# A change to a kernel

A Trainium2 kernel in raw Bass. Each change is traced through the code before it is run; then its result is given, and at the end why.

## The inputs

From the reference program:

~~~python
D_MODEL = 1024
BATCH = 1
SEQ = 512
DEPTH = 2
GRID_W = 64
CTX_LEN = 256
EPS = 1e-6
NEG = -1e30
Q_BLOCK = 128
ROPE_DIM = 64
ROPE_THETA = 10000.0
A_HEADS = 8
A_KV_HEADS = 2
A_HEAD_DIM = ROPE_DIM
A_WINDOW = 128
B_HEADS = 4
B_HEAD_DIM = ROPE_DIM
C_HEADS = 4
C_Q_RANK = 256
C_KV_RANK = 128
C_NOPE_DIM = 128
C_ROPE_DIM = ROPE_DIM
C_V_DIM = 128
D_HEADS = 8
D_HEAD_DIM = 64
D_WIN_ROWS = 8
D_WIN_COLS = 16
MIX_EVEN = A_HEADS * A_HEAD_DIM + B_HEADS * 2 * B_HEAD_DIM
MIX_ODD = C_HEADS * C_V_DIM + D_HEADS * D_HEAD_DIM
EVEN_SPLITS = (A_HEADS * A_HEAD_DIM, A_KV_HEADS * A_HEAD_DIM, A_KV_HEADS * A_HEAD_DIM, B_HEADS * 2 * B_HEAD_DIM, B_HEADS * 2 * B_HEAD_DIM, B_HEADS * 2 * B_HEAD_DIM, MIX_EVEN)
ODD_SPLITS = (C_Q_RANK, C_KV_RANK, C_ROPE_DIM, D_HEADS * D_HEAD_DIM, D_HEADS * D_HEAD_DIM, D_HEADS * D_HEAD_DIM, MIX_ODD)
IN_EVEN = sum(EVEN_SPLITS)
IN_ODD = sum(ODD_SPLITS)
HEAD_DIM = 64
LRU_WIDTH = 512
LRU_BLOCKS = 8
LRU_BLOCK = LRU_WIDTH // LRU_BLOCKS
def setup_inputs(seed=0):
    out = dict(first_inputs(seed))
    for name, value in second_inputs(seed + 1).items():
        if name != "x":
            out[name + "_2"] = value
    return out
def setup_inputs(seed=0):
    import zlib
    import numpy as np
    out = dict(_drawn_inputs(seed))
    spreads = {}
    factors = {'ev_norm_g': 6.452,
     'ev_b_ada': 2.707,
     'ev_a_sink': 8.0,
     'ev_b_lambda': 8.0,
     'ev_b_subln_g': 7.434,
     'od_norm_g': 8.0,
     'od_b_ada': 4.064,
     'od_c_q_norm_g': 8.0,
     'od_c_kv_norm_g': 8.0,
     'od_d_rpb': 8.0,
     'l0_norm_mix_2': 3.319,
     'l0_norm_ffn_2': 4.245,
     'l0_mod_b_2': 3.597,
     'l0_conv_b_2': 8.0,
     'l0_lru_ba_2': 8.0,
     'l0_lru_bx_2': 8.0,
     'l0_cmp_pe_k_2': 8.0,
     'l0_cmp_w1_k_2': 4.308,
     'l0_cmp_w2_k_2': 4.307,
     'l1_norm_mix_2': 5.349,
     'l1_norm_ffn_2': 4.345,
     'l1_mod_b_2': 5.687}
    for name, (base, spread) in spreads.items():
        noise = np.random.default_rng([zlib.crc32(name.encode()), seed]).standard_normal(out[name].shape)
        drawn = base * np.exp(spread * noise) if base else spread * noise
        out[name] = jnp.asarray(drawn.astype(out[name].dtype))
    for name, factor in factors.items():
        out[name] = (out[name] * factor).astype(out[name].dtype)
    return out
~~~

## The kernel

This version passes the check below. Parts that the changes do not touch are left out, as marked.

~~~python
from contextlib import ExitStack
import numpy as np
import concourse.bass as bass
from concourse import mybir
F32 = mybir.dt.float32
F32R = mybir.dt.float32r
ALU = mybir.AluOpType
ACT = mybir.ActivationFunctionType
AXX = mybir.AxisListType.X
NEG = -1e30
LOW = -3e38
EPS = 1e-6
LAM_INIT = 0.2
# ... lines 14 to 19 stand in the diff
def _vec_layout():
    at = 0
    for name, n in (("c", 8), ("cc", 8), ("c2", 8), ("ev_g", 8), ("od_g", 8), ("l0m_g", 8), ("l0f_g", 8),
                    ("l1m_g", 8), ("l1f_g", 8), ("subln", 1), ("cq_g", 2), ("ckv_g", 1), ("conv_w", 16),
                    ("conv_b", 4), ("ba", 4), ("bx", 4), ("lam", 4), ("ev_b", 16),
# ... lines 25 to 29 left out
C_ID, C_ONE, C_COS, C_SIN, C_MA, C_CMP, C_DM, C_ROT, C_VALID = 0, 128, 256, 768, 1280, 1920, 2044, 2108, 2236
NCONST = 2237
# ... lines 32 to 35 left out
        self.at = {}
class Stream:
    def __init__(self, eng):
        self.eng = eng
        self.met = {}
        self.last = None
    def wait_ge(self, signal, event):
        if self.eng is None:
            return
        value = event if isinstance(event, int) else signal.at[event]
        if self.met.get(id(signal), 0) < value:
            self.met[id(signal)] = value
            self.eng.wait_ge(signal.sem, value)
    def then_inc(self, signal, event=None, by=1):
        signal.n += by
        if event is not None:
            signal.at[event] = signal.n
        if self.eng is not None:
            self.last.then_inc(signal.sem, by)
        return signal.n
    def matmul(self, out, lhsT, rhs, start, stop):
        if self.eng is not None:
            self.last = self.eng.matmul(out, lhsT, rhs, start=start, stop=stop, skip_group_check=True)
        return self
# ... lines 60 to 63 left out
    def activation(self, out, in_, func, bias=0.0, scale=1.0, accum=None):
        if self.eng is not None and accum is None:
            self.last = self.eng.activation(out, in_, func, bias=bias, scale=scale)
        elif self.eng is not None:
            self.last = self.eng.activation(out, in_, func, bias=bias, scale=scale, accum_out=accum)
        return self
    def tensor_tensor(self, out, a, b, op):
        if self.eng is not None:
            self.last = self.eng.tensor_tensor(out, a, b, op)
        return self
    def tensor_scalar(self, out, a, s1, s2, op0, op1=None):
        if self.eng is not None and op1 is None:
            self.last = self.eng.tensor_scalar(out, a, s1, None, op0)
        elif self.eng is not None:
            self.last = self.eng.tensor_scalar(out, a, s1, s2, op0, op1)
        return self
    def scalar_tensor_tensor(self, out, a, s, b, op0, op1):
        if self.eng is not None:
            self.last = self.eng.scalar_tensor_tensor(out=out, in0=a, scalar=s, in1=b, op0=op0, op1=op1)
        return self
    def tensor_copy(self, out, a):
        if self.eng is not None:
            self.last = self.eng.tensor_copy(out, a)
        return self
    def memset(self, out, value):
        if self.eng is not None:
            self.last = self.eng.memset(out, value)
        return self
# ... lines 92 to 117 left out
    def dma_start(self, out, in_):
        if self.eng is not None:
            self.last = self.eng.dma_start(out, in_)
        return self
# ... lines 122 to 153 left out
def _ada_steps():
    loads, steps, after = [], [], {}
    i = 0
    for st, (w, c0, cds, g) in STAGES.items():
        for grp in range(6):
# ... lines 159 to 165 stand in the diff
            if st == "od" and kind == 2:
                cds = ("c",)
            rows = [n if len(cds) > 1 else grp % 2 for n in range(len(cds))]
            for j in range(2):
                for kh in range(2):
                    steps.append(("chunk", st, grp, kind, cds, rows, j, kh, i))
# ... lines 172 to 176 left out
ADA_LOADS, ADA_STEPS, ADA_AFTER = _ada_steps()
# ... lines 178 to 188 left out
def program(nc, A, out_d):
    ctx = ExitStack()
    with ctx:
        def sb(name, n):
            return ctx.enter_context(nc.sbuf_tensor(name, [128, n], F32))
        def signal(name):
            return Signal(ctx.enter_context(nc.semaphore(name)))
# ... lines 196 to 200 left out
        H, Hr = sb2("H", 6144)
        GB, GBr = sb2("GB", 6144 + 9984)
        RING, RINGr = sb2("RING", NRING * 2048)
        ADA = sb("ADA", NADA * 1024)
        WK, WKr = sb2("WK", 7680)
        ACC = sb("ACC", 1024)
        GATE = sb("GATE", 2048)
        CN = sb("CN", NCONST)
        VC = sb("VC", NVEC)
        SM = sb("SM", 344)
        EXQ = sb("EXQ", 960)
        PS = ctx.enter_context(nc.psum_tensor("PS", [128, 4096], F32))
        pe_product, pe_turned, pe_scores, pe_flipped, pe_attended = (
            signal(n) for n in ("pe_product", "pe_turned", "pe_scores", "pe_flipped", "pe_attended"))
        act_value, act_exp = signal("act_value"), signal("act_exp")
        dve_value, dve_mod, dve_max, dve_probs = (
            signal(n) for n in ("dve_value", "dve_mod", "dve_max", "dve_probs"))
        pool_value = signal("pool_value")
        of_pe = (pe_product, pe_turned, pe_scores, pe_flipped, pe_attended)
# ... lines 220 to 226 stand in the diff
        bias_in = [signal("bias_in0"), signal("bias_in1")]
# ... lines 228 to 234 stand in the diff
            for s in signals:
                s.at["end", stage] = s.n
        def since(e, stage):
            for s in (*of_pe, *of_act, *of_dve, *of_pool):
                e.wait_ge(s, ("end", stage))
        sm_at = [0]
        def small(n):
            a = sm_at[0]
            sm_at[0] += n
            assert sm_at[0] <= 344
            return SM[:, a:a + n]
        def vec(name, i=0, n=1):
            a, m = VEC[name]
            assert i + n <= m
            return VC[:, a + i:a + i + n]
        ident = CN[:, C_ID:C_ID + 128]
        ones = CN[:, C_ONE:C_ONE + 128]
        cosT = CN[:, C_COS:C_COS + 512]
        sinT = CN[:, C_SIN:C_SIN + 512]
        maskA = CN[:, C_MA:C_MA + 640]
# ... lines 255 to 260 stand in the diff
        for st in STAGES:
            for cd in STAGES[st][2]:
                shiftv[st, cd], scalev[st, cd] = small(8), small(8)
        mhalf = small(4)
        ssq, rsq = small(6), small(6)
        sms = [small(12) for _ in range(4)]
        lamn = small(1)
        l2 = small(2)
# ... lines 269 to 275 stand in the diff
        m8 = {n: small(8) for n in range(1, 4)}
        def brow(ap, n):
            return bass.AP(tensor=ap.tensor, offset=0, ap=[[0, 128], [1, n]])
        def Xt(t, a=0, b=1024):
            return X[:, t * 1024 + a:t * 1024 + b]
# ... lines 281 to 284 left out
        def Hh(st, k, a=0, b=512):
            s = 768 if wide(st) else 512
            return Hr[:, k * s + a:k * s + b]
        def Hl(st, k, a=0, b=512, h=Hr, x=Xr, g=GBr, w=WKr):
            if wide(st):
                return g[:, 10752 + k * 768 + a:10752 + k * 768 + b] if k < 7 else w[:, 6144 + a:6144 + b]
            if k < 4:
                return h[:, 4096 + k * 512 + a:4096 + k * 512 + b]
            return x[:, 2048 + k * 512 + a:2048 + k * 512 + b]
        def Hl_plain(st, k, a=0, b=512):
            return Hl(st, k, a, b, H, X, GB, WK)
        def Gt(k, a=0, b=768):
            return GB[:, k * 768 + a:k * 768 + b]
        def Bg(a, b):
            return GB[:, 6144 + a:6144 + b]
        def bank(i, a=0, b=512):
            return PS[:, i * 512 + a:i * 512 + b]
        def half(ap, h):
# ... lines 303 to 309 stand in the diff
        def ring_view(i, k):
            s, n = i % NRING, PLAN[i][2]
            return RING[:, s * 2048:s * 2048 + n].rearrange("p (k n) -> p k n", k=k)
# ... lines 313 to 333 left out
        def split_weights(i, k):
            v = split_views(i)
            kh = k // 2
# ... lines 337 to 369 left out
        def units_a():
            units = []
            for t in range(4):
# ... lines 373 to 390 left out
                for n in range(2):
                    pv = [(h, z * 128, 128, Bg(va + (4 + z) * 128 + h * 64, va + (4 + z) * 128 + h * 64 + 64),
                           half(bank(6, n * 128, n * 128 + 128), h)) for h in range(2) for z in range(2)]
                    units.append(dict(
# ... lines 395 to 397 left out
                        first=True, last=True, done=(t, 512, 768) if n == 1 else None))
# ... lines 399 to 577 left out
        def tensor(pe):
# ... lines 579 to 581 left out
            def next_bank(event, by):
                turn["at"] += 1
                b = turn["set"][turn["at"] % len(turn["set"])]
                take_bank(b, by)
                where[event] = b
                return b
            def take_bank(b, by):
                for s, event in emptied[b]:
                    pe.wait_ge(s, event)
                emptied[b] = by
            def ada(n):
                for _ in range(n):
                    if cur.i == len(ADA_STEPS) or not ada_step():
                        break
            def ada_until(i):
                while cur.i < i:
                    ada_step()
            def ada_step():
                what, st, grp, kind, cds, rows = ADA_STEPS[cur.i][:6]
# ... lines 601 to 619 left out
            def norm_mod(st, groups, by):
                for f in range(8):
                    for gi, tl in enumerate(groups):
                        b = next_bank(("turn", st, f, gi), by(f, gi))
                        for i, t in enumerate(tl):
                            pe.wait_ge(dve_value, ("xn", st, t))
                            pe.transpose(bank(b, i * 128, (i + 1) * 128),
                                         WK[:, t * 1024 + f * 128:t * 1024 + (f + 1) * 128], ident)
                        pe.then_inc(pe_turned, ("turn", st, f, gi))
# ... lines 629 to 637 left out
            def fm_split(st, i, m, tag, t, by, segs=LOC, then=None):
                Wh, Wl = split_weights(i, 8)
                c = slice(m * 128, (m + 1) * 128)
                for gi, (s0, n) in enumerate(segs):
                    b = next_bank(("p", tag, t, s0), by(s0))
                    for k in range(8):
                        pe.wait_ge(rest_signal(i), ("rest", i, k // 4))
                        wait_h(st, k, gi)
                        hh, hl = Hh(st, k, s0, s0 + n), Hl(st, k, s0, s0 + n)
# ... lines 647 to 652 left out
            def tm_split(st, i, c0, ncol, tag, by, tiles=range(4)):
                Wh, Wl = split_weights(i, 8)
                c = slice(c0, c0 + ncol)
                for t in tiles:
                    b = next_bank(("p", tag, t, 0), by(t))
                    for k in range(8):
                        pe.wait_ge(rest_signal(i), ("rest", i, k // 4))
                        wait_h(st, k, 0 if t < 4 else 1)
                        hh, hl = Hh(st, k, t * 128, (t + 1) * 128), Hl(st, k, t * 128, (t + 1) * 128)
# ... lines 662 to 665 left out
            def fm(i, ks_, m, tag, t, by, segs, src, ready, then=None):
                W = ring_view(i, ks_)
                pe.wait_ge(ring_in[i % NRING], ("ring", i))
# ... lines 669 to 677 left out
            def tm(i, ks_, c0, ncol, tag, by, tiles, src, ready):
                W = ring_view(i, ks_)
                pe.wait_ge(ring_in[i % NRING], ("ring", i))
# ... lines 681 to 689 left out
            def roped(tag, t):
                return lambda s0: [(act_value, ("raw", tag, t))] if s0 == 0 else copied(tag, t, s0)
            def rotate(tag, t, s0):
# ... lines 693 to 698 stand in the diff
                pe.then_inc(pe_product, ("rot", tag, t))
            def gated(tag, t):
                return lambda s0: [(dve_value, ("e", tag, t, s0))]
            def scores(tag, u, U):
                nh = len(U["heads"])
                for h in range(nh):
                    for d in range(U["nb"]):
                        by = (dve_max, ("masked", tag, u, h)) if U["masks"][h] is not None else (act_exp, ("exp", tag, u, h))
# ... lines 707 to 720 left out
            def turned(tag, u, U):
                pe.wait_ge(dve_probs, ("probs", tag, u))
                for gi, g in enumerate(U["groups"]):
# ... lines 724 to 728 left out
                    pe.then_inc(pe_flipped, ("flip", tag, u, gi))
                    if gi == 1:
                        yield
            def products(tag, u, U):
                blocks, by = U["pv"], {}
# ... lines 734 to 811 left out
            def ffn(st, gu, wd):
# ... lines 813 to 821 left out
                for hh in range(2):
                    for cj in range(6):
                        i = FIRST[wd] + hh * 6 + cj
                        Wh, Wl = split_weights(i, 4)
                        for z in range(4 if cj < 5 else 2):
                            f = cj * 4 + z
                            fz = hh * 22 + f
                            pe.wait_ge(dve_value, ("rest", i, z // 2))
                            pe.wait_ge(pool_value, ("al", wd, fz))
                            ah, al = AH_at(fz), AL_at(fz)
                            for t in range(4):
# ... lines 833 to 839 left out
                                if f == 21:
                                    pe.then_inc(pe_product, ("out", wd, t, hh))
                                elif t == 3:
# ... lines 843 to 864 stand in the diff
                    t = 2 * j + m
                    fm_split("ev", j, m, "qa", t, roped("qa", t), ALLT, rotate)
                    ada(2)
# ... lines 868 to 877 left out
            whole = lambda k, gi: wait_h("whole", k, gi)
# ... lines 879 to 892 left out
            def sub_norms(i):
                for at, step in diff_steps(i):
                    t, s0, n = UNITS["B"][at]["done"]
                    sq = sq_of(at, n)
# ... lines 897 to 1111 left out
        def scalar(act):
            cur = Cursor()
            def ada(n):
                for _ in range(n):
                    if cur.i == len(ADA_STEPS) or not ada_step():
                        break
            def ada_until(i):
                while cur.i < i:
                    ada_step()
# ... lines 1121 to 1136 left out
            def round_chunk(i):
                if i in split or not _is_split(i):
                    return
                split.add(i)
                act.wait_ge(ring_in[i % NRING], ("ring", i))
                if SPLIT_BEFORE[i] is not None:
                    act.wait_ge(pe_product, ("chunk", SPLIT_BEFORE[i]))
                for h, (w, hi, lo) in enumerate(split_views(i)):
                    act.activation(hi, w, ACT.Copy).then_inc(act_value, ("round", i, h))
            def norm_tile(st, t, signal_, event):
                act.wait_ge(signal_, event)
                act.activation(WK[:, t * 1024:(t + 1) * 1024], Xt(t), ACT.Square, accum=ssq[:, t:t + 1])
                act.then_inc(act_value, ("sq", st, t))
            def round_h(st, groups):
                for f in range(8):
                    for gi, (a, b) in enumerate(groups):
                        act.wait_ge(dve_value, ("mod_h", st, f, gi))
                        act.activation(Hh(st, f, a, b), Hl_plain(st, f, a, b), ACT.Copy)
                        act.then_inc(act_value, ("hh", st, f, gi))
                    if f == 3 and st != "ev":
                        round_chunk({"l0m": FIRST["l0_in1"], "l0f": FIRST["l0_gu"], "l1m": FIRST["l1_vw"],
                                     "l1f": FIRST["l1_gu"]}[st])
# ... lines 1159 to 1179 left out
            def exps(tag, u, U, hs):
                nk, sm = U["nk"], sms[u % 4]
                for h in hs:
# ... lines 1183 to 1191 left out
                    act.activation(P_at(u, h, 0, nk), src, ACT.Exp, bias=nm,
                                   scale=-1.0 if negated(tag, U) else U["scale"], accum=su)
# ... lines 1194 to 1229 left out
            def ffn(st, gu, wd, each):
                round_h(st, ((0, 512),))
                close(of_act, "norm " + st)
                for f in range(22):
# ... lines 1234 to 1241 left out
                    act.activation(WK[:, f % 2 * 512:f % 2 * 512 + 512], product(gu, 2 * f, 0, 512), ACT.Tanh,
                                   scale=0.5).then_inc(act_value, ("tanh", gu, f))
# ... lines 1244 to 1253 left out
                for hh in range(2):
                    for cj in range(6):
                        i = FIRST[wd] + hh * 6 + cj
                        round_chunk(i)
                        for z in range(4 if cj < 5 else 2):
                            fz = hh * 22 + cj * 4 + z
                            round_a(fz + 1)
                            if z == 0 and cj + hh * 6 < 11:
                                round_chunk(i + 1)
                            if hh and cj * 4 + z == 21:
                                for t in range(4):
                                    each(t)
# ... lines 1266 to 1281 stand in the diff
                since(act, "norm ev")
                for m in range(2):
                    rope("qa", 2 * j + m, ALLT)
# ... lines 1285 to 1295 left out
            attention("A", whole_wait)
# ... lines 1297 to 1308 left out
            def diff_out(tag, u, U):
# ... lines 1310 to 1314 left out
                k = act.activation(o, bank(U["ob"], 0, n), ACT.Copy).then_inc(act_value, ("o", tag, u))
# ... lines 1316 to 1328 left out
            for f in range(8):
# ... lines 1330 to 1332 left out
                act.activation(Ht(f, 0, 512), bank(where["turn", "od", f, 0]), ACT.Identity,
                               bias=shiftv["od", "c"][:, f:f + 1], scale=scalev["od", "c"][:, f:f + 1])
# ... lines 1335 to 1531 left out
        def vector(dve):
            cur = Cursor()
            def own(k):
                dve.wait_ge(dve_value, k)
            def ada(n):
                for _ in range(n):
                    if cur.i == len(ADA_STEPS) or not ada_step():
                        break
            def ada_until(i):
                while cur.i < i:
                    ada_step()
            def ada_step():
                what, st, grp, kind, cds, rows, j, kh, i = ADA_STEPS[cur.i]
# ... lines 1545 to 1555 left out
            def ada_chunk(st, grp, kind, cds, rows, j, kh, i):
                wv = ada_place(i).rearrange("p (k n) -> p k n", k=4)
# ... lines 1558 to 1573 left out
            def ada_apply(st, grp, kind, cds):
                half_ = grp % 2
                for cd in cds:
                    event = ("ada", st, grp, cd)
                    bias = vec(st + "_b", kind * 8 + half_ * 4, 4)
# ... lines 1579 to 1582 left out
                    else:
                        sv = scalev[st, cd][:, half_ * 4:half_ * 4 + 4]
                        own(dve.tensor_tensor(sv, ps, bias, ALU.add).then_inc(dve_value))
                        dve.scalar_tensor_tensor(sv, sv, 1.0, vec(STAGES[st][3], half_ * 4, 4), ALU.add, ALU.mult)
                    dve.then_inc(dve_value, ("mod", st, grp, cd))
            split = set()
            def rest(i):
                if i in split or not _is_split(i) or rest_on_pool(i):
                    return
                split.add(i)
                for h, (w, hi, lo) in enumerate(split_views(i)):
                    dve.wait_ge(act_value, ("round", i, h))
                    dve.tensor_tensor(lo, w, hi, ALU.subtract).then_inc(dve_value, ("rest", i, h))
            def norm_tile(st, t):
                dve.wait_ge(pool_value, ("rs", st, t))
                dve.tensor_scalar(WK[:, t * 1024:(t + 1) * 1024], Xt(t), rsq[:, t:t + 1], None, ALU.mult)
                dve.then_inc(dve_value, ("xn", st, t))
            def final_norm(name, t):
                gb = GB[:, 15104:16128] if name == "fin1" else H[:, 0:1024]
                dve.wait_ge(fin_in[name], name)
                dve.wait_ge(pool_value, ("rs", name, t))
# ... lines 1604 to 1613 stand in the diff
                def lower(f):
                    a, b = groups[0]
                    dve.wait_ge(act_value, ("hh", st, f, 0))
                    dve.tensor_tensor(Hl(st, f, a, b), Hl_plain(st, f, a, b), Hh(st, f, a, b), ALU.subtract)
                    dve.then_inc(dve_value, ("hl", st, f, 0))
                for f in range(8):
                    for gi, (a, b) in enumerate(groups):
                        mods(st, f, cds[gi])
                        dve.wait_ge(pe_turned, ("turn", st, f, gi))
                        sc, sh = scalev[st, cds[gi]][:, f:f + 1], shiftv[st, cds[gi]][:, f:f + 1]
                        dve.tensor_scalar(Hl_plain(st, f, a, b), bank(where["turn", st, f, gi], 0, b - a), sc, sh,
                                          ALU.mult, ALU.add)
                        dve.then_inc(dve_value, ("mod_h", st, f, gi))
# ... lines 1627 to 1641 left out
            def rope(tag, t, segs):
                d, i = dest(tag, t, 0, 512), ROPES.index((tag, t)) % 2
                dve.wait_ge(pe_product, ("rot", tag, t))
                own(dve.tensor_tensor(d, bank(where["rot", tag, t]), sinT, ALU.mult).then_inc(
                    dve_value, ("rs", tag, t)))
                dve.wait_ge(pool_value, ("rc", tag, t))
                dve.tensor_tensor(d, d, WK[:, i * 1024 + 512:i * 1024 + 1024], ALU.add).then_inc(
# ... lines 1649 to 1657 left out
            def maxima(tag, u, U):
                nk, sm, sink = U["nk"], sms[u % 4], U["sink"]
# ... lines 1660 to 1674 left out
                            dve.tensor_tensor_reduce(P_at(u, h, a0, a1), S[:, a0:a1], mask, -U["scale"], init, ALU.add,
                                                     ALU.min, nm)
# ... lines 1677 to 1683 left out
                        k = dve.tensor_scalar(nm, m, -U["scale"], None, ALU.mult).then_inc(dve_max)
# ... lines 1685 to 1749 left out
                dve.tensor_scalar(r, bank(where["sq", key], 0, nt), 1.0 / div, EPS, ALU.mult, ALU.add)
# ... lines 1751 to 1755 left out
            def out_proj(name, st, tiles, cds, each):
                for n, t in enumerate(tiles):
                    cd = cds[0] if t < 4 else cds[1]
# ... lines 1759 to 1770 left out
            def ffn(st, gu, wd, each):
# ... lines 1772 to 1788 left out
                for hh in range(2):
# ... lines 1790 to 1794 left out
                    for t in range(4):
# ... lines 1796 to 1798 left out
                        dve.wait_ge(act_value, ("gate", st, 4 + hh, "c2"))
                        if b > 2:
                            dve.wait_ge(pool_value, ("x", wd, b - 3))
                        dve.wait_ge(pe_product, ("out", wd, t, hh))
                        dve.tensor_tensor(tmp, bank(b), GATE[:, at:at + 512], ALU.mult)
                        dve.then_inc(dve_value, ("gated", wd, t, hh))
# ... lines 1805 to 1807 left out
            dve.wait_ge(const_in, "const")
            for key in ("c", "cc", "c2"):
                dve.wait_ge(act_value, ("cond", key))
# ... lines 1811 to 1842 stand in the diff
                    ada(2)
            rope("ka", 0, ALLT)
            for t in range(6):
# ... lines 1846 to 1851 left out
                dve.tensor_tensor(Ht(k), Hh("ev", k, 0, 768), Hl("ev", k, 0, 768), ALU.add)
# ... lines 1853 to 1890 left out
                dve.tensor_scalar(Ht(f, 512, 768), bank(where["turn", "od", f, 1], 0, 256),
                                  scalev["od", "cc"][:, f:f + 1], shiftv["od", "cc"][:, f:f + 1], ALU.mult, ALU.add)
# ... lines 1893 to 1939 left out
                dve.tensor_tensor(ex3, ex3, dm, ALU.add).then_inc(dve_value, ("bias", h))
# ... lines 1941 to 2157 left out
        def gpsimd(pool):
            cur = Cursor()
            def own():
                if pool_value.n:
                    pool.wait_ge(pool_value, pool_value.n)
            def ada(n):
                for _ in range(n):
                    if cur.i == len(ADA_STEPS) or not ada_step():
                        break
            def ada_until(i):
                while cur.i < i:
                    ada_step()
            def ada_step():
                what, st, grp, kind, cds, rows, j, kh, i = ADA_STEPS[cur.i]
                if what == "apply" and kind == 2 and st not in cur.allowed:
                    return True
                cur.i += 1
                if what == "chunk" and j == 0 and kh == 0:
# ... lines 2176 to 2183 stand in the diff
            def rest(i):
                if i in split or not _is_split(i) or not rest_on_pool(i):
                    return
                split.add(i)
                for h, (w, hi, lo) in enumerate(split_views(i)):
                    own()
                    pool.wait_ge(act_value, ("round", i, h))
                    pool.tensor_tensor(lo, w, hi, ALU.subtract).then_inc(pool_value, ("rest", i, h))
            def norm_tile(st, t):
                r = rsq[:, t:t + 1]
                own()
                pool.wait_ge(act_value, ("sq", st, t))
                pool.tensor_scalar(r, ssq[:, t:t + 1], 1.0 / 1024, EPS, ALU.mult, ALU.add).then_inc(pool_value)
                own()
                pool.tensor_tensor(r, r, mhalf[:, 0:1], ALU.pow).then_inc(pool_value, ("rs", st, t))
            def lower(st, gi, a, b):
                for f in range(8):
                    own()
                    pool.wait_ge(act_value, ("hh", st, f, gi))
                    pool.tensor_tensor(Hl(st, f, a, b), Hl_plain(st, f, a, b), Hh(st, f, a, b), ALU.subtract)
                    pool.then_inc(pool_value, ("hl", st, f, gi))
# ... lines 2205 to 2212 left out
            def power(key, i, nt):
                r = cn_r[i % 2][:, 0:nt]
                own()
                pool.wait_ge(dve_value, ("rs", key))
# ... lines 2217 to 2229 left out
            def ffn(st, gu, wd, each):
# ... lines 2231 to 2235 left out
                for fz in range(44):
# ... lines 2237 to 2242 left out
                    if fz == 22:
                        for t in range(4):
                            add(wd, t, 0, t, WK[:, 6144 + t % 3 * 512:6656 + t % 3 * 512])
                for t in range(4):
# ... lines 2247 to 2258 stand in the diff
                for m in range(2):
                    rope("qa", 2 * j + m)
                    ada(2)
# ... lines 2262 to 2268 left out
                pool.tensor_tensor(Ht(k), Hh("ev", k, 0, 768), Hl("ev", k, 0, 768), ALU.add)
# ... lines 2270 to 2292 left out
            pool.memset(EXQ[:, 0:768], 0.0).then_inc(pool_value)
# ... lines 2294 to 2345 left out
            for t in range(4):
                wb = t % 2 * 2048
                u, sq = WK[:, wb:wb + 512], WK[:, wb + 1536:wb + 2048]
# ... lines 2349 to 2387 left out
        def sync(sp):
            cur = Cursor()
            ring_at = [0]
            def ada(n):
                for _ in range(n):
                    if cur.i == len(ADA_STEPS) or not ada_step():
                        break
            def ada_until(i):
                while cur.i < i:
                    ada_step()
            def ada_load(i):
                if i < len(ADA_LOADS):
                    w, j = ADA_LOADS[i]
                    sp.dma_start(ada_place(i), A[w][j]).then_inc(ada_landed(i), ("ada_in", i), 16)
            def ada_step():
                what, st, grp, kind, cds, rows, j, kh, i = ADA_STEPS[cur.i]
# ... lines 2404 to 2406 left out
                if what == "chunk":
                    if kind == 2 and j == 0 and kh == 0:
                        w, c0 = STAGES[st][0], STAGES[st][1] + grp * 512
                        for n in rows:
                            sp.wait_ge(pool_value, ("acc", st, grp, n))
                            sp.dma_start(ACC[0:1, n * 512:(n + 1) * 512], A[w + "_b"][:, c0:c0 + 512])
                            sp.then_inc(bias_in[n], ("bias", st, grp, n), 16)
                    if i >= NEARLY:
                        sp.wait_ge(dve_mod, ("chunk", i))
                        ada_load(i + NADA)
                return what != "sum"
            def load():
                i = ring_at[0]
                ring_at[0] += 1
                if i < len(PLAN):
                    name, j, n = PLAN[i]
                    s = i % NRING
                    if i >= NRING:
                        sp.wait_ge(pe_product, ("chunk", i - NRING))
                    sp.dma_start(RING[:, s * 2048:s * 2048 + n], A[name][j]).then_inc(ring_in[s], ("ring", i), 16)
            def rpb(h):
                r = raw_at(h)
                for z in range(2):
                    src = bass.AP(tensor=A["rpb"].tensor, offset=h * 593 + 16, ap=[[1, 64], [31, 15], [1, 64]])
                    dst = r[64 * z:64 * z + 64, 64 * z:64 * z + 960].rearrange("p (r c) -> p r c", c=64)
                    sp.dma_start(dst, src).then_inc(rpb_in[h % 6], ("rpb", h), 16)
            def ffn(st):
                for f in range(22):
                    load()
                    ada(3)
                ada_until(ADA_AFTER[st, 5])
# ... lines 2438 to 2455 stand in the diff
                load()
            load()
            ada(2)
# ... lines 2459 to 2481 left out
            for h in range(6):
                sp.wait_ge(pool_value, ("raw", h))
# ... lines 2484 to 2690 left out
~~~

## The check

Each version is built for the chip and then run in the instruction-level simulator with its race detector on. The run must end, and the outputs must be finite and agree with the reference within bounds. A version can fail by a data race, a semaphore race, a deadlock, NaN or inf, wrong values, a read of memory that it has not written, or a refusal by the build. The simulator fills memory that was never written with NaN and refuses most reads of bytes that still belong to an earlier tile. The race detector takes semaphore waits and drains, with what follows from them, as order. Queue order serves between TensorE's matmuls and transposes, except in the row-tile case below; on another engine it does not order a compute instruction's write after an earlier compute instruction's read, whatever the distance. It also counts as data races, when nothing orders them, two engines on one PSUM bank and 32-partition quadrant, reads included; two matmuls from different row tiles of one tiling mode into one bank and quadrant; and two Pool instructions in which different Q7 cores both read or both write the same 16 partitions, the cores being counted from each operand's start partition. A wait on an engine's compute instruction covers its earlier compute instructions. Most reads of SBUF or PSUM bytes last written under another tensor's name are refused, padding included.

## Change 1, to the kernel above

~~~diff
--- before.py
+++ after.py
@@ -14,6 +14,9 @@
 NRING = 4
 NADA = 2
 NEARLY = 15
+FIRST_GROUPS = (0, 2, 1, 3)
+EARLY_AT = {**{i: 11 + i for i in range(4)}, **{i: i - 1 for i in range(8, 12)}, **{i: i - 4 for i in range(4, 8)},
+            **{i: i - 8 for i in range(12, 15)}}
 SPLIT = ("l0_in1", "l0_in2", "l0_in3", "l0_gts", "l1_vw", "l1_in", "l0_gu", "l0_wd", "l1_gu", "l1_wd")
 GELU_C = 0.7978845608028654
 VEC = {}
@@ -159,7 +162,7 @@
             for j in range(2):
                 for kh in range(2):
                     loads.append((w, (c0 // 256 + grp * 2 + j) * 2 + kh))
-            if st == "ev" and grp < 2:
+            if st == "ev" and grp < 4:
                 i += 4
                 continue
             kind = grp // 2
@@ -220,7 +223,7 @@
         of_act = (act_value, act_exp)
         of_dve = (dve_value, dve_mod, dve_max, dve_probs)
         of_pool = (pool_value,)
-        const_in, x_in = signal("const_in"), signal("x_in")
+        const_in, rest_in, x_in = signal("const_in"), signal("rest_in"), signal("x_in")
         ring_in = [signal(f"ring_in{i}") for i in range(NRING)]
         early_in = [signal(f"early_in{i}") for i in range(NEARLY)]
         ada_in = [signal(f"ada_in{i}") for i in range(NADA)]
@@ -228,7 +231,7 @@
         rpb_in = [signal(f"rpb_in{i}") for i in range(6)]
         fin_in = {n: signal(n + "_in") for n in ("fin1", "fin2")}
         stored = [signal(f"stored{t}") for t in range(4)]
-        every = (*of_pe, *of_act, *of_dve, *of_pool, const_in, x_in, *ring_in, *early_in, *ada_in, *bias_in,
+        every = (*of_pe, *of_act, *of_dve, *of_pool, const_in, rest_in, x_in, *ring_in, *early_in, *ada_in, *bias_in,
                  *rpb_in, *fin_in.values(), *stored)
         where = {}
         def close(signals, stage):
@@ -255,6 +258,8 @@
         rotT = CN[:, C_ROT:C_ROT + 128]
         sk = small(8)
         blam = WK[:, 7000:7256]
+        cpad = EXQ[:, 0:512]
+        length_at = lambda t: WK[:, t * 128:(t + 1) * 128]
         cond = {key: small(8) for key in ("c", "cc", "c2")}
         cond_th = {key: small(8) for key in ("c", "cc", "c2")}
         shiftv, scalev = {}, {}
@@ -269,7 +274,7 @@
         sink8 = small(8)
         gsub = small(1)
         cn_r = [small(4), small(4)]
-        cpair = small(16)
+        pick = small(2)
         l_e, l_s, l_q, l_p, m2sp, hba, hbx = (small(4) for _ in range(7))
         f0s = [small(1) for _ in range(4)]
         pbs = [small(1) for _ in range(2)]
@@ -303,7 +308,7 @@
             return ap[64 * h:64 * h + 64, :]
         def ada_place(i):
             if i < NEARLY:
-                return GB[:, i * 1024:(i + 1) * 1024]
+                return GB[:, EARLY_AT[i] * 1024:(EARLY_AT[i] + 1) * 1024]
             return ADA[:, (i % NADA) * 1024:(i % NADA + 1) * 1024]
         def ada_landed(i):
             return early_in[i] if i < NEARLY else ada_in[i % NADA]
@@ -693,6 +698,7 @@
                 if s0:
                     return
                 i = ROPES.index((tag, t)) % 2
+                pe.wait_ge(rest_in, "all")
                 pe.wait_ge(act_value, ("raw", tag, t))
                 b = next_bank(("rot", tag, t), [(dve_value, ("rs", tag, t))])
                 pe.matmul(bank(b), rotT, WK[:, i * 1024:i * 1024 + 512], True, True)
@@ -843,22 +849,57 @@
                                     pe.then_inc(pe_product)
                             pe_product.at["a_used", wd, fz] = pe_product.n
                         chunk_done(i)
-            b = next_bank("shift", [(dve_value, "shift")])
-            pe.wait_ge(const_in, "const")
-            pe.wait_ge(dve_value, "cpair")
-            for c in range(4):
-                if c == 2:
-                    ada(6)
-                wv = [ada_place(2 * c + kh).rearrange("p (k n) -> p k n", k=4) for kh in range(2)]
-                for f in range(2):
-                    at = bank(b, c * 4 + f * 2, c * 4 + f * 2 + 2)
-                    for k in range(8):
-                        pe.wait_ge(ada_landed(2 * c + k // 4), ("ada_in", 2 * c + k // 4))
-                        pe.matmul(at, wv[k // 4][:, k % 4, f * 128:(f + 1) * 128], cpair[:, 2 * k:2 * k + 2], k == 0,
-                                  k == 7)
-            pe.then_inc(pe_product, "shift")
-            ada_until(ADA_AFTER["ev", 3])
-            norm_mod("ev", [range(4), range(4, 6)], lambda f, gi: [(dve_value, ("mod_h", "ev", f, gi))])
+            turn["set"] = list(range(7))
+            pe.wait_ge(dve_value, "cpad")
+            take_bank(7, [(dve_value, ("first mods", 3))])
+            def first_sums(grp):
+                b = next_bank(("first sums", grp), [(act_value, ("first sums", grp))])
+                for j in range(2):
+                    for kh in range(2):
+                        i = grp * 4 + j * 2 + kh
+                        wv = ada_place(i).rearrange("p (k n) -> p k n", k=4)
+                        pe.wait_ge(ada_landed(i), ("ada_in", i))
+                        for k in range(4):
+                            pe.matmul(half(bank(b, j * 256, j * 256 + 256), k % 2),
+                                      cpad[:, (kh * 4 + k) * 64:(kh * 4 + k) * 64 + 64], wv[:, k, :],
+                                      kh == 0 and k < 2, kh == 1 and k > 1)
+                pe.then_inc(pe_product, ("first sums", grp))
+            def first_mods(grp):
+                pe.wait_ge(dve_value, "pick")
+                pe.wait_ge(act_value, ("first sums", grp))
+                a = ACC[:, grp % 2 * 512:grp % 2 * 512 + 512] if grp < 2 else GATE[:, grp % 2 * 512:grp % 2 * 512 + 512]
+                for f in range(4):
+                    pe.matmul(bank(7, grp * 8 + f * 2, grp * 8 + f * 2 + 2), a[:, f * 128:(f + 1) * 128], pick, True,
+                              True)
+                if grp > 1:
+                    pe.then_inc(pe_product, ("first mods", grp))
+            def first_turned(f):
+                for gi, tl in enumerate((range(4), range(4, 6))):
+                    b = next_bank(("turn", "ev", f, gi),
+                                  [(act_value, ("mod_h", "ev", f, 1)) if gi else (dve_value, ("mod_h", "ev", f, 0))])
+                    for i, t in enumerate(tl):
+                        pe.wait_ge(dve_value, ("xn", "ev", t))
+                        pe.matmul(bank(b, i * 128, (i + 1) * 128), Xt(t, f * 128, f * 128 + 128), length_at(t), True,
+                                  True)
+                    pe.then_inc(pe_turned, ("turn", "ev", f, gi))
+            first_sums(0)
+            first_sums(2)
+            first_mods(0)
+            first_mods(2)
+            pe.wait_ge(x_in, "x")
+            for f in range(4):
+                first_turned(f)
+            first_sums(1)
+            first_turned(4)
+            first_turned(5)
+            first_sums(3)
+            pe_product.at["early used"] = pe_product.n
+            pe.wait_ge(dve_value, ("first mods", 2))
+            first_mods(1)
+            first_mods(3)
+            first_turned(6)
+            first_turned(7)
+            turn["set"] = list(range(8))
             close(of_pe, "norm ev")
             for j in range(2):
                 for m in range(2):
@@ -1266,16 +1307,40 @@
             act.wait_ge(const_in, "const")
             for key in ("c", "cc", "c2"):
                 act.activation(cond_th[key], vec(key, 0, 8), ACT.Tanh, scale=0.5).then_inc(act_value, ("cond", key))
+            act.wait_ge(x_in, "x")
+            for t in range(6):
+                act.activation(H[:, t * 1024:(t + 1) * 1024], Xt(t), ACT.Square, accum=ssq[:, t:t + 1])
+                act.then_inc(act_value, ("sq", "ev", t))
+            def first_sums(grp):
+                act.wait_ge(pe_product, ("first sums", grp))
+                a = ACC[:, grp % 2 * 512:grp % 2 * 512 + 512] if grp < 2 else GATE[:, grp % 2 * 512:grp % 2 * 512 + 512]
+                act.activation(a, bank(where["first sums", grp]), ACT.Copy).then_inc(act_value, ("first sums", grp))
+            def first_norm(f):
+                act.wait_ge(dve_value, ("first mods", 2 + f // 4))
+                act.wait_ge(pe_turned, ("turn", "ev", f, 1))
+                act.activation(Hl_plain("ev", f, 512, 768), bank(where["turn", "ev", f, 1], 0, 256), ACT.Identity,
+                               bias=shiftv["ev", "cc"][:, f:f + 1], scale=scalev["ev", "cc"][:, f:f + 1])
+                k = act.then_inc(act_value, ("mod_h", "ev", f, 1))
+                act.wait_ge(dve_value, ("mod_h", "ev", f, 0))
+                act.activation(Hh("ev", f, 0, 512), Hl_plain("ev", f, 0, 512), ACT.Copy)
+                act.then_inc(act_value, ("hh", "ev", f, 0))
+                act.wait_ge(act_value, k)
+                act.activation(Hh("ev", f, 512, 768), Hl_plain("ev", f, 512, 768), ACT.Copy)
+                act.then_inc(act_value, ("hh", "ev", f, 1))
+            first_sums(0)
+            first_sums(2)
+            act.wait_ge(act_value, ("sq", "ev", 5))
+            for f in range(4):
+                first_norm(f)
+            round_chunk(0)
             act.wait_ge(dve_value, "lam sums")
             act.activation(l2, l2, ACT.Exp).then_inc(act_value, "lam exps")
-            ada(6)
-            act.wait_ge(dve_value, "lam")
-            for t in range(6):
-                norm_tile("ev", t, x_in, "x")
-            ada_until(ADA_AFTER["ev", 3])
-            round_h("ev", ((0, 512), (512, 768)))
+            first_sums(1)
+            first_sums(3)
+            for f in range(4, 8):
+                first_norm(f)
             close(of_act, "norm ev")
-            act.wait_ge(pe_turned, ("end", "norm ev"))
+            act.wait_ge(rest_in, "all")
             for j in range(2):
                 round_chunk(j)
                 round_chunk(j + 1)
@@ -1604,10 +1669,7 @@
                 dve.scalar_tensor_tensor(Xt(t), Xt(t), rsq[:, t:t + 1], gb, ALU.mult, ALU.mult)
                 dve.then_inc(dve_value, ("x", name, t))
             def mods(st, f, cd):
-                if st == "ev":
-                    own("shift")
-                else:
-                    own(("mod", st, f // 4, cd))
+                own(("mod", st, f // 4, cd))
                 own(("mod", st, 2 + f // 4, cd))
             def norm_mod(st, groups):
                 cds, behind_ = STAGES[st][2], []
@@ -1811,32 +1873,65 @@
                 own(dve.scalar_tensor_tensor(cond[key], cond_th[key], 1.0, vec(key, 0, 8), ALU.add, ALU.mult).then_inc(
                     dve_value))
                 dve.tensor_scalar(cond[key], cond[key], 0.5, None, ALU.mult).then_inc(dve_value, ("condition", key))
+            dve.wait_ge(pool_value, "cpad")
+            for n, cd in enumerate(("c", "cc")):
+                own(("condition", cd))
+                dve.tensor_copy(cpad[:, n::64], cond[cd]).then_inc(dve_value, "cpad")
+            dve.tensor_tensor(pick, ident[:, 0:2], ident[:, 64:66], ALU.add).then_inc(dve_value, "pick")
+            dve.tensor_scalar(gsub, vec("subln"), (1.0 - LAM_INIT) * 0.5, None, ALU.mult).then_inc(dve_value)
+            for t in range(6):
+                dve.wait_ge(pool_value, ("rs", "ev", t))
+                dve.tensor_scalar(length_at(t), ident, rsq[:, t:t + 1], None, ALU.mult)
+                dve.then_inc(dve_value, ("xn", "ev", t))
+            def first_mods(grp):
+                f = grp % 2 * 4
+                dve.wait_ge(pe_product, ("first mods", 2 + grp % 2))
+                for n, cd in enumerate(("c", "cc")):
+                    d = (scalev if grp > 1 else shiftv)["ev", cd][:, f:f + 4]
+                    dve.tensor_tensor(d, bank(7, grp * 8, grp * 8 + 8)[:, n::2], vec("ev_b", grp * 4, 4), ALU.add)
+                    k = dve.then_inc(dve_value, ("first mods", grp))
+                    if grp > 1:
+                        own(k)
+                        dve.scalar_tensor_tensor(d, d, 1.0, vec("ev_g", f, 4), ALU.add, ALU.mult)
+                        dve.then_inc(dve_value, ("first mods", grp))
+            def first_norm(f):
+                own(("first mods", 2 + f // 4))
+                dve.wait_ge(pe_turned, ("turn", "ev", f, 0))
+                dve.tensor_scalar(Hl_plain("ev", f, 0, 512), bank(where["turn", "ev", f, 0]),
+                                  scalev["ev", "c"][:, f:f + 1], shiftv["ev", "c"][:, f:f + 1], ALU.mult, ALU.add)
+                dve.then_inc(dve_value, ("mod_h", "ev", f, 0))
+            def first_lower(f):
+                dve.wait_ge(act_value, ("hh", "ev", f, 0))
+                dve.tensor_tensor(Hl("ev", f, 0, 512), Hl_plain("ev", f, 0, 512), Hh("ev", f, 0, 512), ALU.subtract)
+                dve.then_inc(dve_value, ("hl", "ev", f, 0))
+            def norm_half(f0):
+                for f in range(f0, f0 + 4):
+                    first_norm(f)
+                    if f > f0:
+                        first_lower(f - 1)
+                first_lower(f0 + 3)
+            first_mods(0)
+            first_mods(2)
+            norm_half(0)
+            dve.wait_ge(rest_in, "rest")
             lw = WK[:, 7256:7384]
             dve.tensor_tensor(lw[:, 0:64], blam[:, 0:64], blam[:, 64:128], ALU.mult).then_inc(dve_value)
             own(dve.tensor_tensor(lw[:, 64:128], blam[:, 128:192], blam[:, 192:256], ALU.mult).then_inc(dve_value))
             dve.tensor_reduce(l2, lw.rearrange("p (a b) -> p a b", a=2), AXX, ALU.add).then_inc(dve_value, "lam sums")
             dve.tensor_scalar(sink8, sk, -1.0, None, ALU.mult).then_inc(dve_value)
-            dve.tensor_scalar(gsub, vec("subln"), (1.0 - LAM_INIT) * 0.5, None, ALU.mult).then_inc(dve_value)
+            rest(0)
             dve.wait_ge(act_value, "lam exps")
             own(dve.tensor_tensor(lamn, l2[:, 1:2], l2[:, 0:1], ALU.subtract).then_inc(dve_value))
             dve.tensor_scalar(lamn, lamn, -LAM_INIT, None, ALU.add).then_inc(dve_value, "lam")
-            for n, cd in enumerate(("c", "cc")):
-                own(("condition", cd))
-                dve.tensor_copy(cpair[:, n::2], cond[cd]).then_inc(dve_value, "cpair")
-            ada(6)
-            for t in range(6):
-                norm_tile("ev", t)
-            ada_until(ADA_AFTER["ev", 3])
-            dve.wait_ge(pe_product, "shift")
-            for n, cd in enumerate(("c", "cc")):
-                dve.tensor_tensor(shiftv["ev", cd], bank(where["shift"], 0, 16)[:, n::2], vec("ev_b", 0, 8), ALU.add)
-                dve.then_inc(dve_value, "shift")
-            norm_mod("ev", ((0, 512), (512, 768)))
+            first_mods(1)
+            first_mods(3)
+            norm_half(4)
             close(of_dve, "norm ev")
             for j in range(2):
                 rest(j)
                 rest(j + 1)
                 if j == 0:
+                    dve.wait_ge(rest_in, "all")
                     since(dve, "norm ev")
                 for m in range(2):
                     rope("qa", 2 * j + m, ALLT)
@@ -2176,8 +2271,7 @@
                     for n in rows:
                         before = ROW_BEFORE[st, grp, n]
                         own()
-                        if before is not None:
-                            pool.wait_ge(pe_product, before)
+                        pool.wait_ge(pe_product, ("first mods", 3) if before is None else before)
                         pool.memset(ACC[:, n * 512:(n + 1) * 512], 0.0).then_inc(pool_value, ("acc", st, grp, n))
                 return what != "sum"
             split = set()
@@ -2247,12 +2341,12 @@
                     add(wd, t, 1, 4 + t, WK[:, 6144 + (4 + t) % 3 * 512:6656 + (4 + t) % 3 * 512])
                     each(t)
             pool.memset(mhalf, -0.5).then_inc(pool_value)
-            ada(6)
+            pool.memset(cpad, 0.0).then_inc(pool_value, "cpad")
             for t in range(6):
                 norm_tile("ev", t)
-            ada_until(ADA_AFTER["ev", 3])
             lower("ev", 1, 512, 768)
             close(of_pool, "norm ev")
+            pool.wait_ge(rest_in, "all")
             since(pool, "norm ev")
             for j in range(2):
                 rest(j + 1)
@@ -2438,18 +2532,23 @@
                 for cj in range(12):
                     load()
             sp.dma_start(VC[:, :], A["vec"]).then_inc(const_in, by=16)
-            sp.dma_start(CN[:, :], A["const"]).then_inc(const_in, by=16)
-            sp.dma_start(sk, brow(A["sink"], 8)).then_inc(const_in, by=16)
-            sp.dma_start(blam, brow(A["blam"], 256)).then_inc(const_in, "const", 16)
+            sp.dma_start(CN[:, 0:256], A["const"][:, 0:256]).then_inc(const_in, "const", 16)
             for t in range(6):
                 src = A["x"][t * 128:(t + 1) * 128, :] if t < 4 else A["ctx"][(t - 4) * 128:(t - 3) * 128, :]
                 sp.dma_start(Xt(t), src).then_inc(x_in, "x", 16)
-            for i in range(NEARLY + NADA):
+            for i in (0, 1, 2, 3, 8, 9, 10, 11):
                 ada_load(i)
-            for i in range(NRING):
+            load()
+            sp.dma_start(sk, brow(A["sink"], 8)).then_inc(rest_in, by=16)
+            sp.dma_start(blam, brow(A["blam"], 256)).then_inc(rest_in, "rest", 16)
+            for i in (4, 5, 6, 7, 12, 13, 14, 15, 16):
+                ada_load(i)
+            load()
+            sp.dma_start(CN[:, 256:NCONST], A["const"][:, 256:NCONST]).then_inc(rest_in, "all", 16)
+            for i in range(2):
                 load()
-            ada(6)
-            ada_until(ADA_AFTER["ev", 3])
+            sp.wait_ge(pe_product, "early used")
+            ada_load(17)
             for j in range(2):
                 ada(2)
                 ada(2)
~~~

### Trace

1. The hunks, in order.
 - Constants: `EARLY_AT` remaps the 15 early chunks inside GB. `FIRST_GROUPS` has no printed use.
 - `_ada_steps`: `ev` groups 0 to 3 leave ADA_STEPS, so the first step has i = 16.
 - Signals: `rest_in` is new and is added to `every`.
 - Views: `cpad` = EXQ[:, 0:512], `length_at(t)` = WK[:, t*128:+128]; `cpair` (16) becomes `pick` (2).
 - `rotate`: PE waits on `rest_in` "all".
 - tensor: `first_sums`, `first_mods` on bank 7, and `first_turned` by matmul with a diagonal; the other banks cycle 0 to 6.
 - scalar: squares go into H, sums into ACC and GATE, plus `first_norm` and an early `round_chunk(0)`.
 - `mods`: the special case for `ev` goes.
 - vector: cpad, pick, diagonals, `first_mods`, `first_norm`, `first_lower`, and the lambda work after `rest_in` "rest".
 - gpsimd: memset of cpad, a wait on ("first mods", 3), and a wait on "all".
 - sync: new load order, CN in two pieces, `sk`, `blam` and CN's tail on `rest_in`, and `ada_load(17)` after "early used".

2. GB placement. Chunks 0..3 sit in slots 11..14, 8..11 in 7..10, 4..7 in 0..3, 12..14 in 4..6. The map is one to one and ends at 15360 of 16128. Does `Hl_plain("ev", f)` at 10752 + 768f overwrite unread weights? It touches slots 10 and up: chunk 11 and chunks 0..3, groups 2 and 0. DVE writes only after `own(("first mods", 2))`, which follows PE's ("first mods", 2), issued after both sums and after ACT's copies of them. Groups 1 and 3 end at 7168. The overlap closes there.

3. Sum arithmetic. `cpad[:, n::64]` has 8 elements, at 64k + n. For j = 0, kh = 0, k = 0 the matmul has K = 128, M = 64, N = 256 into partitions 0..63, start True; k = 1 starts partitions 64..127; k = 2 and 3 accumulate, and so do kh = 1's four. For j = 1 the start clears the bank's bits in those quadrants, but the j = 0 columns are complete by then, and clearing leaves data alone. Rows 0 and 64 hold c, rows 1 and 65 hold cc, the rest zero. `pick` has ones at 0 and 64, and at 1 and 65, so the product over partitions gives the full sums. All 128 rows and 512 columns are written before ACT copies them.

4. Modulation. Bank 7 receives grp*8 + f*2, two columns, each with start True. DVE reads `[:, n::2]`, adds `vec("ev_b", grp*4, 4)`, and for grp > 1 waits on k before the in-place step. Groups 0 and 1 are shift, 2 and 3 scale. Could PE write bank 7 while DVE reads it? `pe.wait_ge(dve_value, ("first mods", 2))` precedes `first_mods(1)`, and later use of the bank waits on ("first mods", 3).

5. Turned tiles. X[token, feature] as stationary against diag(rs) gives features by tokens, scaled. `xn` is awaited per tile. Banks run s0:1, s2:2, f0:3,4, f1:5,6, f2:0,1, f3:2,3, s1:4, f4:5,6, f5:0,1, s3:2, f6:3,4, f7:5,6. Bank 1 at f2 waits on ACT's first sums 0; bank 4 at s1 waits on ACT's mod_h(0, 1); bank 4 at f6 waits on ACT's first sums 1. Each reuse carries its reader's event.

6. Is there a cycle? ACT stops at "lam sums" before `first_sums(1)`. DVE reaches it after `norm_half(0)`, which needs PE f0..f3 and ACT hh 0..3, all earlier. DVE's `rest(0)` needs ACT's `round_chunk(0)`, earlier than ACT's lambda wait. "lam exps" then frees DVE. PE's `first_mods(1)` needs ACT's copy 1. No cycle is found.

7. Shared buffers. Squares fill H[0:6144] and Hr later takes hh; `act.wait_ge(act_value, ("sq", "ev", 5))` orders ACT's own writes. ACC and GATE are read by PE; Pool's memset waits on ("first mods", 3) when `before is None`, and ACT's later work follows `since`. WK: diagonals end at 768, Hl 7 at 6144..6912, blam at 7000..7256, lw at 7256..7384. The old `act.wait_ge(pe_turned, ("end", "norm ev"))` is gone; where `split_views(0)` writes is left out, so that place stays undecided.

8. ADA slots: chunk 15 is in ADA slot 1, 16 in slot 0. `ada_load(17)` into slot 1 waits on "early used", taken after `first_sums(3)`, the reader of 15. Step 16 then loads 18. Consistent.

9. CN: the first DMA covers columns 0..255, which hold ident and ones; `const_in` reaches 32 and "const" is the final total, so neither DMA can stand in for the other.

10. Does `rest_in` have that property? Sync issues:
 `sp.dma_start(sk, ...).then_inc(rest_in, by=16)` makes 16,
 `sp.dma_start(blam, ...).then_inc(rest_in, "rest", 16)` makes 32,
 `sp.dma_start(CN[:, 256:NCONST], ...).then_inc(rest_in, "all", 16)` makes 48.
 Between the second and third come `ada_load` of 4..7 and 12..16, and `load()` number 1. `ada_load` has no wait. `load()` waits only when i >= NRING = 4, and here i = 1. So nothing makes sync hold CN's DMA until the first two have landed or until DVE has passed 32.

11. DVE then does `dve.wait_ge(rest_in, "rest")`, that is, >= 32, and reads `blam` and `sk`. Could 32 come without blam? sk's 16 plus CN's 16 is 32, and so are partial counts of all three. The Trainium skill's DMA page says completion is not FIFO per issuing engine, and that two DMAs in flight on one semaphore let a later one's increments fill the count for an earlier one. The loads in between impose no completion order. The intermediate wait can therefore be met by different increments.

12. Do the other signals share this pattern? `x_in` is awaited only at 96, `early_in` has one signal per chunk, `ring_in` and `ada_in` one per slot with reuse behind a consumer wait. `rest_in` "all" at 48 is the final total and is sound. Only "rest" is an intermediate value with a later increment unordered against it.

13. Weighing. The arithmetic, bank turns and engine order hold on the printed lines. The ambiguous wait at 32 is built into every schedule, since the increment to 48 is never ordered after DVE's wait; the possible stale read of blam is its consequence. The forecast is a semaphore race on `rest_in`. The unseen destination of `split_views(0)` is a lesser risk.

Verdict before the run: it fails with a semaphore race (chance of passing: 10 in 100).

### Result

The version failed with a semaphore race.

~~~text
SemaphoreRace: DVE (I-13174) waits for semaphore $113 rest_in >= 32, which can be met by SP (I-19758) (incremented it to 16), SP (I-19759) (incremented it to 32) and also by SP (I-19759) (incremented it to 32), SP (I-19770) (incremented it to 48): on hardware the wait may pass after either.
~~~

## Trying a fix

Step 11 found this fault. In the message, SP (I-19758), SP (I-19759) and SP (I-19770) are the DMAs of `sk`, `blam` and the tail of `CN`; DVE (I-13174) waits for 32. The repair gives `sk` and `blam` their own signal, whose total is 32.

~~~diff
--- before.py
+++ after.py
@@ -225,4 +225,5 @@
         of_pool = (pool_value,)
         const_in, rest_in, x_in = signal("const_in"), signal("rest_in"), signal("x_in")
+        lam_in = signal("lam_in")
         ring_in = [signal(f"ring_in{i}") for i in range(NRING)]
         early_in = [signal(f"early_in{i}") for i in range(NEARLY)]
@@ -232,5 +233,5 @@
         fin_in = {n: signal(n + "_in") for n in ("fin1", "fin2")}
         stored = [signal(f"stored{t}") for t in range(4)]
-        every = (*of_pe, *of_act, *of_dve, *of_pool, const_in, rest_in, x_in, *ring_in, *early_in, *ada_in, *bias_in,
+        every = (*of_pe, *of_act, *of_dve, *of_pool, const_in, rest_in, lam_in, x_in, *ring_in, *early_in, *ada_in, *bias_in,
                  *rpb_in, *fin_in.values(), *stored)
         where = {}
@@ -1914,5 +1915,5 @@
             first_mods(2)
             norm_half(0)
-            dve.wait_ge(rest_in, "rest")
+            dve.wait_ge(lam_in, "rest")
             lw = WK[:, 7256:7384]
             dve.tensor_tensor(lw[:, 0:64], blam[:, 0:64], blam[:, 64:128], ALU.mult).then_inc(dve_value)
@@ -2540,6 +2541,6 @@
                 ada_load(i)
             load()
-            sp.dma_start(sk, brow(A["sink"], 8)).then_inc(rest_in, by=16)
-            sp.dma_start(blam, brow(A["blam"], 256)).then_inc(rest_in, "rest", 16)
+            sp.dma_start(sk, brow(A["sink"], 8)).then_inc(lam_in, by=16)
+            sp.dma_start(blam, brow(A["blam"], 256)).then_inc(lam_in, "rest", 16)
             for i in (4, 5, 6, 7, 12, 13, 14, 15, 16):
                 ada_load(i)
~~~

`lam_in` ends at 32, so DVE's wait needs both `sk` and `blam`. `rest_in` now counts only the tail of `CN`, and its "all" becomes 16. Waiters on "all" no longer cover `blam` directly, but DVE, its printed reader, waits on `lam_in` before `close(of_dve, "norm ev")`. One more semaphore is used. The larger risk is a hidden second fault, likely at the left-out destination of `split_views(0)`, which `round_chunk(0)` now writes earlier. Chance of passing: 77 in 100.

The patched version passed the check.

The pass confirms that the split of `rest_in` removes the race; the patched version was not run on a chip. The patch cures the fault: each printed wait on `rest_in` or `lam_in` now needs every increment of its signal. It uses one more semaphore. The risk named at `split_views(0)` was likely at best, resting on left-out lines, and the check found no fault there.

## Why change 1 failed

For a wait for at least a count of DMA increments, an increment that it did not count must be ordered after the wait, or after the increments that it counted. The increment of `CN`'s tail met neither condition: sync issues that DMA without waiting for `sk` and `blam` to land or for DVE to pass 32. Before the change, VC, CN, `sk` and `blam` all counted on `const_in`, and "const" was the total, 64.

A chip could be harmed: DVE might read `blam` or `sk` before it landed. The Trainium skill's DMA page reports stale reads of this kind on trn2; this kernel was not run there.

The trace in hindsight. The forecast was right. Step 11 decided it, building on the counts in step 10. Its example, sk plus CN, leaves blam missing; the message lists blam plus CN, which leaves sk missing. Both follow from the same wait.

Step 5's bank numbers assume a starting value of `turn["at"]` that is not printed, though the reader events of each reuse follow from the cycle. Step 7 left the target of `split_views(0)` open. The patched version keeps the early `round_chunk(0)` and leaves out the `pe_turned` wait as the change did, so its pass closes that doubt in the simulator, and likewise the cycle in step 6 and the placement in steps 2 and 8.

To carry over. When a consumer waits at an intermediate count of a semaphore that only DMAs raise, check whether each later increment of that semaphore is ordered after that wait, or after the increments that the wait counted; if neither, the count can be met by the wrong increments.
